# A change to a kernel

A Trainium2 kernel in Tile. Each change is traced through the code before it is run; then its result is given, and at the end why.

## The inputs

From the reference program:

~~~python
D_MODEL = 1024
BATCH = 1
SEQ = 1024
DEPTH = 1
N_MEM = 256
EPS = 1e-6
HEAD_DIM = 64
DIL_PATTERNS = ((128, 1), (512, 4), (2048, 16))
N_GROUPS = len(DIL_PATTERNS)
ATTN_SLOTS = 4
ATTN_HEADS = N_GROUPS * ATTN_SLOTS
ATTN_WIDTH = ATTN_HEADS * HEAD_DIM
ATTN_OUT = ATTN_SLOTS * HEAD_DIM
ROT_DIM = HEAD_DIM // 4
ROPE_THETA = 500000.0
CONV_WIDTH = 768
CONV_K = 3
MEM_HEADS = 4
MEM_HEAD_DIM = 128
MEM_WIDTH = MEM_HEADS * MEM_HEAD_DIM
N_BRANCH = 3
IN_SIZES = (ATTN_WIDTH, ATTN_WIDTH, ATTN_WIDTH, CONV_WIDTH, CONV_WIDTH, CONV_WIDTH,
            MEM_WIDTH, N_BRANCH * D_MODEL)
IN_COLS = sum(IN_SIZES)
IN_SPLITS = tuple(int(c) for c in np.cumsum(IN_SIZES)[:-1])
N_EXPERT_GROUPS = 4
EXPERTS_PER_GROUP = 8
N_EXPERTS = N_EXPERT_GROUPS * EXPERTS_PER_GROUP
TOP_K = 2
EXPERT_FF = 512
MOE_BLOCK = 256
kernel_name = 'hybrid_dilated_conv_mem_hmoe_block'
~~~

The reference program's inputs, by name, type and shape:

~~~text
x: float32 [1, 1024, 1024]
mem: float32 [1, 256, 1024]
positions: int32 [1, 1024]
g_mix: float32 [1, 1024]
g_mem: float32 [1, 1024]
w_in: float32 [1, 1024, 8192]
g_qn_attn: float32 [1, 64]
g_kn_attn: float32 [1, 64]
w_conv: float32 [1, 3, 768]
w_mem_kv: float32 [1, 1024, 1024]
g_qn_mem: float32 [1, 128]
g_kn_mem: float32 [1, 128]
w_proj_attn: float32 [1, 256, 1024]
w_proj_conv: float32 [1, 768, 1024]
w_proj_mem: float32 [1, 512, 1024]
w_out: float32 [1, 1024, 1024]
g_ffn: float32 [1, 1024]
w_router_group: float32 [1, 1024, 4]
b_router_group: float32 [1, 4]
w_router_expert: float32 [1, 1024, 32]
b_router_expert: float32 [1, 32]
w_gate: float32 [1, 32, 1024, 512]
w_up: float32 [1, 32, 1024, 512]
w_down: float32 [1, 32, 512, 1024]
~~~

## The kernel

This version passes the check below. Parts that the changes do not touch are left out, as marked.

~~~python
import math
from fractions import Fraction
from contextlib import ExitStack
import numpy as np
import concourse.bass as bass
import concourse.tile as tile
from concourse import mybir
from concourse.masks import make_identity
from concourse._compat import with_exitstack
F32 = mybir.dt.float32
F32R = mybir.dt.float32r
BF = mybir.dt.bfloat16
I32 = mybir.dt.int32
U32 = mybir.dt.uint32
AF = mybir.ActivationFunctionType
OP = mybir.AluOpType
# ... lines 17 to 19 left out
P = 128
S = 1024
D = 1024
NT = S // P
KT = D // P
# ... lines 25 to 27 left out
HD = 64
# ... lines 29 to 42 left out
class WStream:
# ... lines 44 to 48 left out
    def add(self, shape, loads):
        self.specs.append((shape, loads))
# ... lines 51 to 84 left out
    def done(self, i, k=1):
# ... lines 86 to 88 left out
        self.pump(k)
    def pump(self, k=1):
        while k > 0 and self.n_split < min(len(self.specs), self.n_done + self.hl_bufs):
            self._split()
            k -= 1
class Emit:
# ... lines 95 to 97 left out
    def later(self, n, fn, first=False):
        self.q.insert(0 if first else len(self.q), (self.t + n, fn))
    def _due(self, all_=False):
        while True:
            for k, (t, fn) in enumerate(self.q):
# ... lines 103 to 108 left out
    def unit(self, fn):
        fn()
        self.t += 1
        self._due()
# ... lines 113 to 117 left out
def tile_hybrid_block(ctx, tc, x, mem, positions, g_mix, g_mem, w_in, g_qn_attn, g_kn_attn,
                      w_conv, w_mem_kv, g_qn_mem, g_kn_mem, w_proj_attn, w_proj_conv,
# ... lines 120 to 124 left out
    mem = mem[0]
# ... lines 126 to 134 left out
    m8 = ctx.enter_context(tc.tile_pool(name="m8", bufs=2))
# ... lines 136 to 140 left out
    hbuf = dram.tile([S, D], F32, name="hbuf")
    kv_d = dram.tile([P, 2 * D], F32, name="kv_d")
    tab_d = [dram.tile([CAP * NE, 2], F32, name=f"tab_d{k}") for k in range(NTB)]
    E = Emit()
    def a8(name, dt=F32):
        return bigA.tile([P, 2, 1024], dt, name=name, tag="a8")
    def b8(name, dt=F32):
        return bigB.tile([P, 2, 1024], dt, name=name, tag="b8")
# ... lines 149 to 155 left out
        return small.tile(shape, dt, name=name, tag=name, **({"bufs": bufs} if bufs else {}))
    def bc_rows(ap, n):
        return bass.AP(tensor=ap.tensor, offset=ap.offset, ap=[[0, P], [1, n]])
    def rsqrt(ss, n, inv_d):
        a = st([P, n], f"rq_a{n}")
        nc.vector.tensor_scalar(a, ss, inv_d, EPS, op0=OP.mult, op1=OP.add)
        y = st([P, n], f"rq_y{n}")
        nc.vector.tensor_scalar(y.bitcast(I32), a.bitcast(I32), -0.5, float(0x5F3759DF),
                                op0=OP.mult, op1=OP.add)
        t = st([P, n], f"rq_t{n}")
        for _ in range(3):
            nc.vector.scalar_tensor_tensor(t, y, -0.5, y, op0=OP.mult, op1=OP.mult)
            nc.vector.tensor_tensor(t, t, a, OP.mult)
            nc.vector.scalar_tensor_tensor(y, t, 1.5, y, op0=OP.add, op1=OP.mult)
        return y
    def rsqrt_pool(ss, n, inv_d):
        a, y, t = (st([P, n], f"rp_{c}{n}", bufs=1) for c in "ayt")
        nc.gpsimd.tensor_scalar(a, ss, inv_d, EPS, op0=OP.mult, op1=OP.add)
        nc.gpsimd.tensor_scalar(y.bitcast(I32), a.bitcast(I32), -0.5, float(0x5F3759DF),
                                op0=OP.mult, op1=OP.add)
        for _ in range(3):
            nc.gpsimd.tensor_tensor(t, y, y, OP.mult)
            nc.gpsimd.tensor_tensor(t, t, a, OP.mult)
            nc.gpsimd.tensor_scalar(t, t, -0.5, 1.5, op0=OP.mult, op1=OP.add)
            nc.gpsimd.tensor_tensor(y, y, t, OP.mult)
        return y
# ... lines 182 to 185 left out
        nc.tensor.matmul(ps, lhsT=ll, rhs=rh, start=False, stop=last)
    def split(hi, lo, src, g=None):
        if g is None:
            nc.scalar.activation(hi, src, AF.Copy)
            nc.vector.tensor_tensor(lo, src, hi.bitcast(F32), OP.subtract)
        else:
            nc.scalar.activation(hi, src, AF.Copy, scale=g)
            nc.vector.scalar_tensor_tensor(lo, src, g, hi.bitcast(F32), op0=OP.mult, op1=OP.subtract)
# ... lines 194 to 201 stand in the diff
    ws = WStream(nc, wraw, whl, 5, 8)
    w_in_k = w_in.rearrange("(k p) c -> p k c", p=P)
    def blk(wk, k0, nk, c0, ncol):
        return ws.add([nk, ncol], [(0, nk * ncol, (nk, ncol), wk[:, k0:k0 + nk, c0:c0 + ncol])])
    W = {}
    def plan_qk(g):
        W["qk", g] = []
        for kt in range(KT):
            W["qk", g].append(ws.add([2, 256], [
                (0, 256, (256,), w_in_k[:, kt, C_Q + g * 256:C_Q + (g + 1) * 256]),
                (256, 512, (256,), w_in_k[:, kt, C_K + g * 256:C_K + (g + 1) * 256])]))
    def plan_proj(b, wp, nk):
        wpk = wp.rearrange("(k p) c -> p k c", p=P)
        W["proj", b] = []
        for cb in range(4):
            gch = [blk(w_in_k, 2 * c, 2, C_GATE + b * 1024 + cb * 256, 256) for c in range(4)]
            pch = [blk(wpk, 2 * c, 2, cb * 256, 256) for c in range(nk // 2)]
            W["proj", b].append((gch, pch))
    def plan_conv():
        W["conv"] = []
        for j in range(6):
            W["conv"].append([ws.add([3, 128], [
                (0, 384, (3, 128),
                 w_in_k[:, kt, C_CONV:C_CONV + 2304].rearrange("p (s c) -> p s c", s=3)
                 [:, :, j * 128:(j + 1) * 128])]) for kt in range(KT)])
    def plan_wide(key, wk, c0):
        W[key] = [blk(wk, kt, 1, c0, 512) for kt in range(KT)]
# ... lines 229 to 240 stand in the diff
                  for cb in range(4)]
    w_pa_k = w_proj_attn.rearrange("(k p) c -> p k c", p=P)
    W["proj0"] = [blk(w_pa_k, 0, 2, cb * 256, 256) for cb in range(4)]
    plan_conv()
    plan_proj(1, w_proj_conv, 6)
    plan_wide("qm", w_in_k, C_QM)
    plan_proj(2, w_proj_mem, 4)
    w_out_k = w_out.rearrange("(k p) c -> p k c", p=P)
    for h in range(2):
        plan_wide(("out", h), w_out_k, h * 512)
    MH = 128
    msc = MH ** -0.5
# ... lines 253 to 256 left out
    def head_norm(pool, ps, g_tile, bufs):
        sq = smb("sq")
        nc.scalar.activation(sq, ps, AF.Square)
        ss = st([P, 4], "ss4")
        nc.vector.tensor_reduce(ss, sq.rearrange("p (h d) -> p h d", d=MH), AX.X, OP.add)
        y = rsqrt(ss, 4, 1.0 / MH)
        qn = pool.tile([P, 4, MH], F32, name="mqn", tag="mqn", bufs=bufs)
        nc.vector.tensor_tensor(qn, ps.rearrange("p (h d) -> p h d", d=MH),
                                y[:, :, None].to_broadcast([P, 4, MH]), OP.mult)
        nc.gpsimd.tensor_tensor(qn, qn, g_tile[:, None, :].to_broadcast([P, 4, MH]), OP.mult)
# ... lines 267 to 286 stand in the diff
        square(ssx_[half], i, xrow[4 * half + i])
    def x_scale(half):
        y = rsqrt(ssx_[half], 4, 1.0 / D)
        for i in range(4):
            r = xrow[4 * half + i]
            if i % 2:
                nc.scalar.activation(r, r, AF.Copy, scale=y[:, i:i + 1])
            else:
                nc.vector.tensor_scalar(r, r, y[:, i:i + 1], None, op0=OP.mult)
    def x_piece(half, kt):
        o = slice(half * 512, (half + 1) * 512)
        p = trb() if kt % 2 else smb()
        for a in range(4):
            nc.tensor.transpose(p[:, a * P:(a + 1) * P], xrow[4 * half + a][:, kt * P:(kt + 1) * P],
                                ident)
        split(hT[kt][:, 0, o], hT[kt][:, 1, o], p, gT[:, 0, kt:kt + 1])
    csg = atc.tile([P, 2, 2, NT, 16], F32, name="csg")
    def rope_tables():
        pi_ = t0.tile([P, NT], I32, name="posi")
# ... lines 306 to 314 left out
        def parts(unit, bits, n):
            c, rem = [], unit
            for _ in range(n):
                q = Fraction(2) ** (math.floor(math.log2(float(rem))) - bits + 1)
                v = int(rem / q) * q
                c.append(float(v))
# ... lines 321 to 327 left out
        def turns(n, a, unit):
            nc.gpsimd.tensor_scalar(n, a, float(1 / unit), MAGIC, op0=OP.mult, op1=OP.add)
# ... lines 330 to 349 left out
        def sines():
# ... lines 351 to 357 left out
            for s in range(2):
                for c, v in ((0, n2), (1, n1)):
                    nc.gpsimd.tensor_tensor(
                        csg[:, s, c].rearrange("p t (a e) -> p t a e", a=2),
                        v[:, :, None, :].to_broadcast([P, NT, 2, 8]),
                        gqk[:, s, 0:ROT].rearrange("p (a e) -> p a e", a=2)[:, None]
                        .to_broadcast([P, NT, 2, 8]), OP.mult)
        return sines
    og = {}
    jp = atc.tile([P, 256], F32, name="jp")
    maskI = atc.tile([P, 256], F32, name="maskI")
    maskE = atc.tile([P, 128], F32, name="maskE")
    mask3 = atc.tile([P, 128], F32, name="mask3")
    gkm = atc.tile([P, 1], F32, name="gkm")
    wc = const.tile([P, 6, 3], F32, name="wc")
    gqk = atc.tile([P, 2, ROT], F32, name="gqk")
    gcol = atc.tile([P, 2], F32, name="gcol")
    nc.gpsimd.memset(gcol, 1.0)
    for s_, g_ in ((0, g_qn_attn), (1, g_kn_attn)):
        nc.gpsimd.dma_start(gqk[:, s_], bc_rows(g_, ROT))
        for h in range(2):
            nc.gpsimd.dma_start(gcol[h * HD + ROT:(h + 1) * HD, s_:s_ + 1],
                                g_[0, ROT:HD].rearrange("(p c) -> p c", c=1))
# ... lines 381 to 388 stand in the diff
        nc.vector.tensor_scalar(maskE[64:128], jp[64:128, :128], 0.0, None, op0=OP.is_le)
        nc.gpsimd.iota(par, pattern=[[1, 128]], base=128, channel_multiplier=-1)
        nc.vector.tensor_scalar(par, par, 1, None, op0=OP.bitwise_and)
        nc.vector.tensor_scalar(mask3, par, 0.0, None, op0=OP.is_equal)
        for m_ in (maskI, maskE, mask3):
            nc.vector.tensor_scalar(m_, m_, -1.0, -NEG, op0=OP.add, op1=OP.mult)
        nc.gpsimd.dma_start(gkm, g_kn_mem[0].rearrange("(p c) -> p c", c=1))
        for kk in range(3):
            nc.gpsimd.dma_start(wc[:, :, kk], w_conv[0, kk].rearrange("(j p) -> p j", p=P))
        nc.scalar.activation(st([P, 1], "nb1", bufs=1), ident[:, 0:1], AF.Exp)
    qT, kT, vv, statg = {}, {}, {}, {}
    def qk_chain(g, t, ps):
        dil = DILS[g]
        sq = smb("sq")
        nc.scalar.activation(sq, ps, AF.Square)
        ss = st([P, 8], "ss8")
        nc.vector.tensor_reduce(ss, sq.rearrange("p (h d) -> p h d", d=HD), AX.X, OP.add)
        y = rsqrt(ss, 8, 1.0 / HD)
        qn = atp.tile([P, 8, HD], F32, name="qn", tag="qn", bufs=3)
        nc.vector.tensor_tensor(qn, ps.rearrange("p (h d) -> p h d", d=HD),
                                y[:, :, None].to_broadcast([P, 8, HD]), OP.mult)
        rot = qn.rearrange("p (s h) d -> p s h d", s=2)[:, :, :, 0:ROT]
        rA = atp.tile([P, 2, 4, ROT], F32, name="rA", tag="rA", bufs=1)
        rB = atp.tile([P, 2, 4, ROT], F32, name="rB", tag="rB", bufs=1)
        for o_, c in ((rA, 0), (rB, 1)):
            nc.gpsimd.tensor_tensor(o_, rot, csg[:, :, c, t][:, :, None, :].to_broadcast([P, 2, 4, ROT]),
# ... lines 415 to 417 left out
        def tp():
# ... lines 419 to 421 left out
            qf = qn.rearrange("p h d -> p (h d)")
            for c in range(4):
                nc.tensor.transpose(p[:, c * P:(c + 1) * P], qf[:, c * P:(c + 1) * P], ident)
            n = P // dil
            L = S // dil
            for c, dst in ((0, qT[g]), (1, kT[g])):
                src = p[:, 2 * c * P:2 * (c + 1) * P].rearrange("p (a i r) -> p a r i", a=2, r=dil)
                d = dst.rearrange("p a (r i) -> p a r i", r=dil)[:, :, :, t * n:(t + 1) * n]
                if c == 0:
                    nc.scalar.activation(d, src, AF.Copy, scale=gcol[:, 0:1])
                else:
                    nc.vector.tensor_scalar(d, src, gcol[:, 1:2], None, op0=OP.mult)
        lag = {NT - 2: 3, NT - 1: 4} if g == 0 else {t_: 4 for t_ in range(NT - 3, NT)}
        E.later(4 if t == 0 else lag.get(t, 3), tp)
# ... lines 436 to 446 stand in the diff
                    mm3(ps, hcols(kt, slice(t * P, (t + 1) * P)), (w[:, 0], w[:, 1]),
                        kt == 0, kt == KT - 1)
                    if t == NT - 1:
                        ws.done(W["qk", g][kt], kt % 2)
                    if (g, t) == (0, 0) and kt + 4 < KT:
                        x_piece(0, kt + 4)
                        x_square(1, kt)
                        ws.pump()
                    if g == 0 and t in (2, 3) and kt % 2:
                        x_piece(1, 4 * (t - 2) + kt // 2)
# ... lines 457 to 463 stand in the diff
                ws.pump()
            return u
        return [unit(t) for t in range(NT)]
    def v_units(g, cuts=()):
        dil = DILS[g]
        vts = {}
        def turn(p, ct, T):
# ... lines 471 to 477 left out
        def keep(ct, hf, ps):
            if dil < 8:
                vts[ct, hf] = atp.tile([P, 512], F32, name="vT", tag="vT", bufs=3)
                nc.scalar.activation(vts[ct, hf], ps, AF.Copy)
                return
            for k in range(2):
                def f(k=k):
                    if hf == 0:
                        vts[ct, k] = atp.tile([P, 512], F32, name="vT", tag="vT", bufs=3)
# ... lines 487 to 492 left out
                if k:
                    E.later(0, f)
                else:
                    f()
        def tp(ct, q):
# ... lines 498 to 511 left out
        def unit(ct, hf):
            o = slice(hf * 512, (hf + 1) * 512)
            def gen():
                ps = bank()
                for kt in range(KT):
                    w = ws.get(W["v", g][kt // 2])
                    c = (kt % 2) * 256 + ct * P
                    mm3(ps, (w[:, 0, c:c + P], w[:, 1, c:c + P]), hcols(kt, o), kt == 0, kt == KT - 1)
                    if ct == 1 and hf == 1 and kt % 2:
                        ws.done(W["v", g][kt // 2], 0)
                    if kt in cuts:
                        yield
                keep(ct, hf, ps)
                if hf == 1:
                    for q in range(2):
                        E.later(2 * q + 2 if cuts else q + 1, tp(ct, q))
                ws.pump()
                yield
            g_ = gen()
            return [lambda: next(g_)] * (len(cuts) + 1)
        return [unit(ct, hf) for ct in range(2) for hf in range(2)]
    memT, mrs = [], []
    def mem_rows(kp):
        if kp == 0:
            memT.extend([b8("memT", F32R), b8("memT", F32R)])
        p = trb()
        for b_ in range(2):
            for a in range(2):
                kt = 2 * kp + b_
                nc.tensor.transpose(p[:, (2 * b_ + a) * P:(2 * b_ + a + 1) * P],
                                    xm[:, a, kt * P:(kt + 1) * P], ident)
        for b_ in range(2):
            kt = 2 * kp + b_
            v_ = memT[kt // 4].rearrange("p s (k m) -> p s k m", k=4)
            split(v_[:, 0, kt % 4], v_[:, 1, kt % 4], p[:, b_ * 256:(b_ + 1) * 256],
                  gT[:, 1, kt:kt + 1])
        if kp == 3:
# ... lines 549 to 556 stand in the diff
            for kt in range(KT):
                w = ws.get(W[key][kt])
                v_ = memT[kt // 4].rearrange("p s (k m) -> p s k m", k=4)
                c = slice(m_ * P, (m_ + 1) * P)
                mm3(ps, (v_[:, 0, kt % 4, c], v_[:, 1, kt % 4, c]), (w[:, 0], w[:, 1]),
                    kt == 0, kt == KT - 1)
                if m_ == 1:
                    ws.done(W[key][kt], kt % 2)
                if kt in cuts:
                    yield
            r = mrs[0][:, m_:m_ + 1]
            if key == "mv":
                stg = atp.tile([P, 512], F32, name="stg", tag="stg", bufs=1)
                nc.scalar.activation(stg, ps, AF.Copy, scale=r)
                nc.gpsimd.dma_start(kv_d[:, D + m_ * 512:D + (m_ + 1) * 512], stg)
            else:
                qn = atp.tile([P, 4, MH], F32, name="mkn", tag="qn", bufs=3)
                nc.scalar.activation(qn.rearrange("p h d -> p (h d)"), ps, AF.Copy, scale=r)
                sq = smb("sq")
# ... lines 576 to 584 stand in the diff
                    for h in range(4):
                        nc.tensor.transpose(p[:, h * P:(h + 1) * P], qn[:, h], ident)
                    nc.vector.tensor_scalar(stg, p, gkm[:, 0:1], None, op0=OP.mult)
# ... lines 588 to 603 stand in the diff
        for h in range(nh):
            c = slice(h * nk, (h + 1) * nk)
            nc.vector.tensor_tensor_reduce(out=pt[:, c], in0=ps[h], in1=mask, scale=1.0,
                                           scalar=-3e38, op0=OP.add, op1=OP.max,
                                           accum_out=sg[:, qt, 0, h0 + h:h0 + h + 1])
        nb = st([P, 4], "nb")
        nc.vector.tensor_scalar(nb[:, :nh], sg[:, qt, 0, h0:h0 + nh], -0.125, None, op0=OP.mult)
        for h in range(nh):
            c = slice(h * nk, (h + 1) * nk)
            nc.scalar.activation(pt[:, c], pt[:, c], AF.Exp, bias=nb[:, h:h + 1], scale=0.125,
                                 accum_out=sg[:, qt, 1, h0 + h:h0 + h + 1])
        return pt
    def pT_of(pt):
        p = trb()
        for c in range(4):
            nc.tensor.transpose(p[:, c * P:(c + 1) * P], pt[:, c * P:(c + 1) * P], ident)
        r = atp.tile([P, 512], F32, name="pTs", tag="pTs")
        nc.scalar.activation(r, p, AF.Copy)
        return r
    def att_units(g):
# ... lines 624 to 628 left out
        og[g] = b8(f"og{g}")
# ... lines 630 to 634 left out
        def interior(r, i0, kt0, qt, pr):
            t0_ = r * L + i0
            def u():
# ... lines 638 to 643 left out
                pt = softmax_unit(ps, 2, 256, maskI, qt, 2 * pr, g)
                def pv():
                    r_ = pT_of(pt)
                    def fin():
                        po = smb("po")
                        for h in range(2):
                            for kb in range(2):
                                c = (2 * h + kb) * P
                                nc.tensor.matmul(
                                    po[h * 64:(h + 1) * 64, :P],
                                    lhsT=v[:, kt0 + kb, (2 * pr + h) * 64:(2 * pr + h + 1) * 64],
# ... lines 655 to 661 stand in the diff
            base = r * L
            def u():
                ps = four()
                for h in range(4):
                    for s, (i0, kt_) in enumerate(((L - 64, kt_hi), (0, kt_lo))):
                        nc.tensor.matmul(ps[h][s * 64:(s + 1) * 64],
                                         lhsT=sel(q, h)[:, base + i0:base + i0 + 64],
                                         rhs=sel(k, h)[:, kt_ * P:(kt_ + 1) * P],
                                         start=True, stop=True)
                pt = softmax_unit(ps, 4, P, maskE, qt, 0, g)
                def pv():
                    r_ = pT_of(pt)
                    def fin():
                        po = smb("po")
                        for h in range(4):
                            for s, kt_ in enumerate((kt_hi, kt_lo)):
                                c = (h // 2) * P + s * 64
                                nc.tensor.matmul(
                                    po[(h % 2) * 64:(h % 2 + 1) * 64, c:c + 64],
                                    lhsT=v[:, kt_, h * 64:(h + 1) * 64],
                                    rhs=r_[:, h * P + s * 64:h * P + s * 64 + 64],
                                    start=True, stop=True)
                        pv_ = po[:, :256].rearrange("p (a c) -> p a c", a=2)
# ... lines 685 to 691 stand in the diff
            def u():
                ps = four()
                for h in range(4):
                    nc.tensor.matmul(ps[h],
                                     lhsT=sel(q, h)[:, T * P:(T + 1) * P],
                                     rhs=sel(k, h)[:, T * P:(T + 1) * P], start=True, stop=True)
                pt = softmax_unit(ps, 4, P, mask3, T, 0, g)
                def pv():
                    r_ = pT_of(pt)
                    def fin():
                        po = smb("po")
                        for h in range(4):
                            nc.tensor.matmul(
                                po[(h % 2) * 64:(h % 2 + 1) * 64, (h // 2) * P:(h // 2 + 1) * P],
                                lhsT=v[:, T, h * 64:(h + 1) * 64], rhs=r_[:, h * P:(h + 1) * P],
                                start=True, stop=True)
# ... lines 708 to 714 stand in the diff
            for s in range(7):
                for pr in range(2):
                    interior(0, 64 + 128 * s, s, s, pr)
            edge(0, 7, 0, 7)
        elif g == 1:
            for r in range(4):
                for pr in range(2):
                    interior(r, 64, 2 * r, r, pr)
# ... lines 723 to 742 left out
    def att_group(g, before, fillers, at):
        statg[g] = st([P, NT, 2, 4], "statg", bufs=2)
        for u in qk_units(g):
            E.unit(u)
        for u in before:
            E.unit(u)
        units = att_units(g)
        for i, u in enumerate(units):
            while at and at[0] == i:
                E.unit(fillers.pop(0))
                at.pop(0)
            E.unit(u)
        for u in fillers:
            E.unit(u)
        E.later(4, lambda: put_stats(g))
    oT = {}
    def group_weights(ftp):
# ... lines 760 to 769 left out
        mb = mx[:, :, None, :].to_broadcast([P, NT, 3, 4])
# ... lines 771 to 780 left out
    def combine(ftp, ee, sel, oT1):
# ... lines 782 to 788 left out
        for pr in range(2):
            oT[pr] = b8("oT0", F32R) if pr == 0 else oT1
            for hf in range(2):
# ... lines 792 to 802 left out
                E.later(1 + 2 * pr + hf, u)
    merged = []
    def gate_steps(chunks, jj, o, last, cuts=()):
        pg = bank()
        for kt in range(KT):
            w = ws.get(chunks[kt // 2])
            c = (kt % 2) * 256 + jj * P
            mm3(pg, (w[:, 0, c:c + P], w[:, 1, c:c + P]), hcols(kt, o), kt == 0, kt == KT - 1)
            if last and kt % 2:
                ws.done(chunks[kt // 2])
# ... lines 813 to 817 left out
    def proj_mm(chunks, nk, zT, jj, o, last):
        pp = bank()
        for kt in range(nk):
            w = ws.get(chunks[kt // 2])
# ... lines 822 to 824 left out
            if last and kt % 2:
                ws.done(chunks[kt // 2])
# ... lines 827 to 829 left out
    def gate0(cb, jj, hf, o, last, raw=False, cuts=()):
        g = gate_steps(W["gate0"][cb], jj, o, last, cuts)
        def step():
            next(g)
            ws.pump()
        def end():
            pg = next(g)
            if len(merged) <= cb:
                E.flush()
                merged.append(a8("merged"))
            m_ = merged[cb][:, jj, o]
            if raw:
                nc.scalar.activation(m_, pg, AF.Copy)
                E.later(40, lambda: nc.scalar.activation(m_, m_, AF.Sigmoid))
            else:
                nc.scalar.activation(m_, pg, AF.Sigmoid)
            ws.pump()
        return [step] * len(cuts) + [end]
    def proj0(cb, jj, hf, o, last):
        def u():
            pp = proj_mm([W["proj0"][cb]], 2, oT, jj, o, last)
            m_ = merged[cb][:, jj, o]
            nc.vector.tensor_tensor(m_, pp, m_, OP.mult)
            ws.pump()
        E.unit(u)
    def project(b, nk, zT, tp_, mid=None, gates={}):
        for cb in range(4):
            gch, pch = W["proj", b][cb]
            for jj, hf, o, last in halves:
                def u(jj=jj, hf=hf, o=o, last=last, cb=cb, gch=gch, pch=pch):
# ... lines 860 to 863 left out
                        mid()
                    pp = proj_mm(pch, nk, zT, jj, o, last)
                    m_ = merged[cb][:, jj, o]
                    nc.vector.tensor_tensor(sg, pp, sg, OP.mult)
                    nc.gpsimd.tensor_tensor(m_, m_, sg, OP.add)
                    ws.pump()
                E.unit(u)
# ... lines 871 to 885 stand in the diff
    for u in sum(g0[4:6], []):
        E.unit(u)
    at.close()
    with tc.tile_pool(name="oT1p", bufs=1) as o1p:
        oT1 = o1p.tile([P, 2, S], F32R, name="oT1")
        with tc.tile_pool(name="ftp", bufs=1) as ftp:
            ee, sel = group_weights(ftp)
            for u in sum(g0[6:10], []):
                E.unit(u)
            combine(ftp, ee, sel, oT1)
            for u in sum(g0[10:], []):
                E.unit(u)
            assert not E.q
        for g_ in gate_units:
            proj0(*g_)
    with tc.tile_pool(name="zp", bufs=1) as zp:
        zT = [b8(f"zT{j}", F32R) for j in range(4)]
        zT += [zp.tile([P, 2, S], F32R, name=f"zT{j}", tag=f"zT{j}") for j in range(4, 6)]
        with tc.tile_pool(name="cvp", bufs=1) as cv:
# ... lines 905 to 907 left out
            for j in range(6):
                cxs = {}
                def cpart(s, hf, j=j):
                    ps = bank()
                    o = slice(hf * 512, (hf + 1) * 512)
                    for kt in range(KT):
                        w = ws.get(W["conv"][j][kt])
# ... lines 915 to 917 left out
                        if s == 1 and hf == 1:
                            ws.done(W["conv"][j][kt])
# ... lines 920 to 935 left out
                    ws.pump(2)
                for s in (0, 2, 1):
                    for hf in range(2):
                        E.unit(lambda s=s, hf=hf: cpart(s, hf))
# ... lines 940 to 945 left out
    kvs = mp.tile([P, 2 * D], F32, name="kvs")
    nc.gpsimd.dma_start(kvs, kv_d)
    kmT = kvs[:, 0:D].rearrange("p (h m) -> p h m", h=4)
    vm = kvs[:, D:2 * D].rearrange("p (k c) -> p k c", k=2)
    gqm = mp.tile([P, MH], F32, name="gqm")
    nc.gpsimd.dma_start(gqm, bc_rows(g_qn_mem, MH))
    mpt = mps.enter_context(tc.tile_pool(name="mpt", bufs=2))
    omT = [b8(f"omT{h}", F32R) for h in range(4)]
    mq, mP = {}, {}
    CUTS = (1, 3, 4, 6)
    def mem_q(t):
        ps = bank()
        for kt in range(KT):
            w = ws.get(W["qm"][kt])
            mm3(ps, hcols(kt, slice(t * P, (t + 1) * P)), (w[:, 0], w[:, 1]), kt == 0, kt == KT - 1)
            if t == NT - 1:
                ws.done(W["qm"][kt])
# ... lines 963 to 966 left out
    def mem_qT(t):
        qn = mq.pop(t)
        p = trb()
        for h in range(4):
            nc.tensor.transpose(p[:, h * P:(h + 1) * P], qn[:, h], ident)
# ... lines 972 to 974 left out
    def mem_s(t, qm):
        sps, nbs = [], []
        for hp in range(2):
# ... lines 978 to 984 left out
            sps.append(ps)
            nbs.append(nb)
        def softmax():
            dns = []
            for hp in range(2):
                pt = mpt.tile([P, 512], F32, name="mpP", tag="mpP", bufs=4)
                dn = st([P, 2], "mdn")
                for h in range(2):
                    c = slice(h * 256, (h + 1) * 256)
                    nc.scalar.activation(pt[:, c], sps[hp][:, c], AF.Exp, bias=nbs[hp][:, h:h + 1],
                                         scale=msc, accum_out=dn[:, h:h + 1])
                mP[t, hp] = pt
                dns.append(dn)
            for hp in range(2):
                nc.vector.reciprocal(dns[hp], dns[hp])
                pv_ = mP[t, hp].rearrange("p (h m) -> p h m", h=2)
                nc.gpsimd.tensor_tensor(pv_, pv_, dns[hp][:, :, None].to_broadcast([P, 2, 256]),
                                        OP.mult)
        return softmax
    def mem_pT(t, hp):
        pt = mP.pop((t, hp))
        p = trb()
        for c in range(4):
            nc.tensor.transpose(p[:, c * P:(c + 1) * P], pt[:, c * P:(c + 1) * P], ident)
# ... lines 1009 to 1030 left out
    for t in range(NT + 3):
        def u(t=t):
# ... lines 1033 to 1048 left out
            if b >= 0:
                mem_pv(b, 0, r_)
                carry.append((b, 1, mem_pT(b, 1)))
# ... lines 1052 to 1055 left out
            ws.pump()
        E.unit(u)
    mem_pv(*carry.pop())
    mps.close()
    def msplit(t):
        m_ = m8.tile([P, 2, KT, P], F32R, name="mt", tag="m8")
        for cb in range(4):
            c = slice(2 * cb, 2 * cb + 2)
            split(m_[:, 0, c], m_[:, 1, c], merged[cb][:, :, t * P:(t + 1) * P])
        return m_
# ... lines 1066 to 1069 left out
    iob = post.tile([P, P], BF, name="iob")
    iot = post.tile([P, NE], F32, name="iot")
    tri = post.tile([P, P], BF, name="tri")
    ones = post.tile([P, P], BF, name="ones")
    pcol = post.tile([P, 1], F32, name="pcol")
    aux = post.tile([P, NT, 9], BF, name="aux")
    base = post.tile([P, 9], BF, name="base")
    prio = post.tile([P, 4], F32, name="prio")
    xe = [post.tile([P, D], F32, name=f"xe{i}") for i in range(2)]
    wts = post.tile([P, 2, NT], F32, name="wts")
    pos = post.tile([P, NT, NE], F32, name="pos")
    toti = post.tile([P, 1], I32, name="toti")
    nx = post.tile([P, NE], F32, name="nx")
    idx = post.tile([P, NR], I32, name="idx")
    lw = post.tile([P, NR], F32, name="lw")
    idx2 = post.tile([P, NE], I32, name="idx2")
    tab = post.tile([P, NTB, NE, 2], F32, name="tab")
    tsrc = post.tile([P, NT, 2, 2], F32, name="tsrc")
    tdst = post.tile([P, NT, 2], I32, name="tdst")
# ... lines 1089 to 1094 left out
    gffn = op_.tile([P, D], F32, name="gffn")
    def router_loads():
# ... lines 1097 to 1101 left out
        nc.gpsimd.dma_start(gffn, bc_rows(g_ffn, D))
    def router_consts():
        nc.gpsimd.tensor_tensor(wr, wr, gfT[:, :, None].to_broadcast([P, KT, 36]), OP.mult)
# ... lines 1105 to 1107 left out
        for t_ in xe:
            nc.gpsimd.memset(t_, 0.0)
# ... lines 1110 to 1117 left out
        nc.gpsimd.tensor_copy(aux[:, :, 0], pcol.to_broadcast([P, NT]))
# ... lines 1119 to 1122 left out
        for c in range(2):
            nc.gpsimd.tensor_scalar(tsrc[:, :, c, 0], iot[:, :NT], float(P), -FAR, op0=OP.mult,
                                    op1=OP.add)
            nc.gpsimd.tensor_tensor(tsrc[:, :, c, 0], tsrc[:, :, c, 0],
                                    pcol.to_broadcast([P, NT]), OP.add)
        nc.gpsimd.tensor_scalar(aux[:, :, 1], iot[:, :NT], -64.0, None, op0=OP.add)
        nc.gpsimd.tensor_scalar(prio, iot[:, 0:4], -1.0, 4.0, op0=OP.mult, op1=OP.add)
    E.later(4, router_loads)
    E.later(6, router_consts)
    project(2, 4, omT, pj, first_split, mgates)
    pjs.close()
    gu_v = [w.rearrange("e (p a) f -> e p (a f)", a=8) for w in (w_gate, w_up)]
    dn_v = w_down.rearrange("e (p a) d -> e p (a d)", a=4)
    class XStream:
# ... lines 1137 to 1143 left out
        def add(self, kind, src):
            self.specs.append((kind, src))
# ... lines 1146 to 1149 left out
        def load(self, queue=None):
            kind, src = self.specs[self.n_raw]
            pool, tag = (bigA, "a8")
            if kind == "gu":
                pool, tag = (r8, "r8") if self.count[kind] % 10 < 6 else (bigB, "b8")
            self.count[kind] += 1
            assert len(self.live[kind]) < self.room[kind]
            self.live[kind].append(self.n_raw)
# ... lines 1158 to 1232 left out
    class Routing:
        def __init__(self, pool):
            T = lambda name, sh, dt=F32: pool.tile(sh, dt, name=name)
# ... lines 1236 to 1238 left out
            self.M = T("Mh", [P, 2, NT, NE], BF)
# ... lines 1240 to 1242 left out
        def top2(self, a, b):
# ... lines 1244 to 1247 left out
            nc.vector.tensor_tensor(l_, l_, rsx[:, a:b, None].to_broadcast(bl), OP.mult)
            nc.vector.tensor_tensor(l_, l_, br[:, None, :].to_broadcast(bl), OP.add)
            nc.vector.tensor_reduce(gmx, l_[:, :, 0:4], AX.X, OP.max)
            nc.vector.tensor_tensor(oh, l_[:, :, 0:4], gmx[:, :, None].to_broadcast(b4), OP.is_ge)
            nc.vector.tensor_tensor(oh, oh, prio[:, None, :].to_broadcast(b4), OP.mult)
            gp = st([P, n], f"gp{n}", bufs=1)
            nc.vector.tensor_reduce(gp, oh, AX.X, OP.max)
            nc.vector.tensor_tensor(oh, oh, gp[:, :, None].to_broadcast(b4), OP.is_equal)
            nc.vector.tensor_scalar(oh, oh, -2.0 * NEG, NEG, op0=OP.mult, op1=OP.add)
            nc.vector.tensor_tensor(em, l_[:, :, 4:36].rearrange("p t (g e) -> p t g e", g=4),
                                    oh[:, :, :, None].to_broadcast(b48), OP.min)
# ... lines 1259 to 1265 left out
            for c in range(2):
                nc.vector.tensor_tensor(self.M[:, c, a:b], iot[:, None, :NE].to_broadcast([P, n, NE]),
                                        self.idf[:, a:b, c][:, :, None].to_broadcast([P, n, NE]),
                                        OP.is_equal)
            nc.vector.tensor_tensor(self.M[:, 0, a:b], self.M[:, 0, a:b], self.M[:, 1, a:b], OP.add)
        def ranks(self, meanwhile):
# ... lines 1272 to 1276 left out
            for i in range(NT - 1):
                nc.tensor.matmul(rk[:, i + 1:], lhsT=ones,
                                 rhs=M[:, 0, i][:, None, :].to_broadcast([P, NT - 1 - i, NE]),
# ... lines 1280 to 1283 left out
        def rest(self):
            T = lambda name, sh: st(sh, name, bufs=1)
# ... lines 1286 to 1290 left out
            nc.vector.tensor_tensor(gd, lg[:, :, 0:4], self.gmx[:, :, None].to_broadcast([P, NT, 4]),
# ... lines 1292 to 1318 left out
        def table_rows(self):
            T = lambda name, sh: st(sh, name, bufs=1)
            pm = moe.tile([P, D], F32, name="pm", tag="ye")[:, :NT * NE]
# ... lines 1322 to 1346 left out
    def slot_rows(pool, e, engs):
        RT[e] = []
        for i in range(NT):
            R = pool.tile([P, CAP], BF, name="R", tag="R", bufs=16)
            engs[i % len(engs)].tensor_scalar(R, iob[:, :CAP], pos[:, i, e:e + 1], None, op0=OP.is_equal)
            RT[e].append(R)
# ... lines 1353 to 1360 left out
    def slots(e, weights=True, rows=True):
# ... lines 1362 to 1364 left out
        for i, R in enumerate(RT.pop(e)):
# ... lines 1366 to 1388 left out
    x1 = [b8("x1") for _ in range(4)]
    for i in range(4):
        nc.sync.dma_start(x1[i], x[2 * i * P:2 * (i + 1) * P].rearrange("(a p) d -> p a d", p=P))
    def scale_rows(t, y):
# ... lines 1393 to 1396 left out
        else:
            h2 = op_.tile([P, D], F32, name="h2", tag="h2", bufs=2)
        nc.vector.scalar_tensor_tensor(h2, x1[t // 2][:, t % 2], y, gffn, op0=OP.mult, op1=OP.mult)
        nc.scalar.dma_start(hbuf[t * P:(t + 1) * P], h2)
    def tail(t, hf):
# ... lines 1402 to 1408 left out
        def norm(t0_, rsqrt=rsqrt, eng=nc.vector):
            n = t + 1 - t0_
            ss = st([P, n], f"ss{n}")
            eng.tensor_tensor(ss, ssx[:, t0_:t + 1, 0], ssx[:, t0_:t + 1, 1], OP.add)
            y = rsqrt(ss, n, 1.0 / D)
            eng.tensor_copy(rsx[:, t0_:t + 1], y)
            def scale():
                for i in range(n):
                    scale_rows(t0_ + i, y[:, i:i + 1])
            return scale
        def tp():
# ... lines 1420 to 1438 left out
        return norm, tp
    route = Routing(post)
    late = {}
    for hf in range(2):
        for t in range(NT):
            def u(t=t, hf=hf):
# ... lines 1445 to 1447 left out
                m_ = mts.pop((hf, t))
                ps = bank()
                for kt in range(KT):
                    w = ws.get(W["out", hf][kt])
                    mm3(ps, (m_[:, 0, kt], m_[:, 1, kt]), (w[:, 0], w[:, 1]),
                        kt == 0, kt == KT - 1)
                    if t == NT - 1:
                        ws.done(W["out", hf][kt])
                    if kt == 5 and "tp" in late:
                        late["lgt"] = late.pop("tp")()
# ... lines 1458 to 1468 left out
                norm, late["tp"] = tail(t, hf)
                if hf == 1 and t in (4, 6):
                    route.top2(*((0, 4) if t == 4 else (4, 6)))
                if hf == 1 and t == 6:
                    late["scale"] = norm(6, rsqrt_pool, nc.gpsimd)
                elif hf == 1 and t == 7:
                    late["norm"] = norm
                elif hf == 1 and t % 2:
                    late["scale"] = norm(t - 1)
                ws.pump()
# ... lines 1479 to 1481 left out
            E.unit(u)
    E.flush()
    ops.close()
    dense.close()
# ... lines 1486 to 1488 left out
    lgt = late["tp"]()
    late["norm"](7)()
# ... lines 1491 to 1506 left out
    def xeT(e):
        v = xe[e % 2][:CAP].rearrange("p (c a) -> p a c", a=KT)
        t = m8.tile([P, 2, KT, CAP], F32R, name="xT", tag="m8")
        for q in range(2):
# ... lines 1511 to 1513 left out
            pv = p.rearrange("p (a c) -> p a c", a=4)
            split(t[:, 0, 4 * q:4 * q + 4], t[:, 1, 4 * q:4 * q + 4], pv)
# ... lines 1516 to 1538 left out
    def actT_e(e):
# ... lines 1540 to 1545 left out
        pv = p.rearrange("p (a c) -> p a c", a=4)
        split(s_[:, 0], s_[:, 1], pv[:, 0:2])
        nc.scalar.activation(t, pv[:, 2:4], AF.Copy)
        AT[e] = t, s_
    def down_e(e):
# ... lines 1551 to 1553 left out
        for a, ch in enumerate(chs):
# ... lines 1555 to 1565 left out
        y = moe.tile([P, D], F32, name="ye", tag="ye")[:CAP]
# ... lines 1567 to 1607 left out
    c8s.close()
    def overflow():
        ov = ExitStack()
        op_ = ov.enter_context(tc.tile_pool(name="ovf", bufs=1))
        T = lambda name, sh, dt=F32: op_.tile(sh, dt, name=name)
# ... lines 1613 to 1615 left out
        for k_ in (1, 2, 4, 8, 16):
            nc.vector.tensor_copy(cu2, cum)
            nc.vector.tensor_tensor(cum[:, k_:], cu2[:, k_:], cu2[:, :NE - k_], OP.add)
# ... lines 1619 to 1625 left out
        with tc.For_i(0, n_ovf, 1):
# ... lines 1627 to 1639 left out
            nc.vector.tensor_tensor(pe_, pos, oh[:, None, :].to_broadcast([P, NT, NE]), OP.mult)
# ... lines 1641 to 1645 left out
            for i in range(NT):
                R = op_.tile([P, P], BF, name="o_R", tag="o_R", bufs=2)
# ... lines 1648 to 1655 left out
            gi = T("o_gi", [P, 1], I32)
# ... lines 1657 to 1660 left out
            wi = T("o_wi", [P, 2], I32)
# ... lines 1662 to 1688 left out
            for src in (g_r, u_r):
# ... lines 1690 to 1695 left out
                gu.append(ps)
# ... lines 1697 to 1712 left out
            y = T("o_y", [P, D])
# ... lines 1714 to 1721 left out
        ov.close()
    overflow()
_INS = ['x', 'mem', 'positions', 'g_mix', 'g_mem', 'w_in', 'g_qn_attn', 'g_kn_attn', 'w_conv',
        'w_mem_kv', 'g_qn_mem', 'g_kn_mem', 'w_proj_attn', 'w_proj_conv', 'w_proj_mem', 'w_out',
        'g_ffn', 'w_router_group', 'b_router_group', 'w_router_expert', 'b_router_expert',
        'w_gate', 'w_up', 'w_down']
_OUTS = [((1, S, D), 'float32')]
def kernel(**inputs):
# ... lines 1730 to 1734 left out
    for name in _INS:
        a = np.ascontiguousarray(inputs[name])
        arrays[f"in_{name}_dram"] = a
        args.append(nc.dram_tensor(f"in_{name}_dram", a.shape, mybir.dt.from_np(a.dtype),
                                   kind="ExternalInput").ap())
    for i, (shape, dtype) in enumerate(_OUTS):
        dt = mybir.dt.from_np(np.dtype(dtype))
        args.append(nc.dram_tensor(f"out_{i}_dram", shape, dt, kind="ExternalOutput").ap())
# ... lines 1743 to 1746 left out
~~~

## The check

Each version is built for the chip and then run in the instruction-level simulator with its race detector on. The run must end, and the outputs must be finite and agree with the reference within bounds. A version can fail by a data race, a semaphore race, a deadlock, NaN or inf, wrong values, a read of memory that it has not written, or a refusal by the build. The simulator fills memory that was never written with NaN and refuses most reads of bytes that still belong to an earlier tile. Tile gives a tile its slot at its first write; tiles of one tag take their slots in the order in which the code first writes them, while other ready work may be reordered; a deadlock over slots is found when the kernel is built.

## Change 1, to the kernel above

~~~diff
--- before.py
+++ after.py
@@ -194,8 +194,8 @@
     ident = const.tile([P, P], F32, name="ident")
     make_identity(nc, ident)
     gT = const.tile([P, 2, KT], F32, name="gT")
+    nc.scalar.dma_start(gT[:, 1], g_mem[0].rearrange("(k p) -> p k", p=P))
     nc.gpsimd.dma_start(gT[:, 0], g_mix[0].rearrange("(k p) -> p k", p=P))
-    nc.gpsimd.dma_start(gT[:, 1], g_mem[0].rearrange("(k p) -> p k", p=P))
     dense = ExitStack()
     wraw = dense.enter_context(tc.tile_pool(name="wrawp", bufs=5))
     whl = dense.enter_context(tc.tile_pool(name="whlp", bufs=8))
@@ -229,12 +229,12 @@
     w_kv_k = w_mem_kv.rearrange("(k p) c -> p k c", p=P)
     def plan_v(g):
         W["v", g] = [blk(w_in_k, 2 * c, 2, C_V + g * 256, 256) for c in range(4)]
+    plan_wide("mk", w_kv_k, 0)
     plan_qk(0)
     plan_v(0)
     plan_v(1)
     plan_qk(1)
     plan_v(2)
-    plan_wide("mk", w_kv_k, 0)
     plan_wide("mv", w_kv_k, 512)
     plan_qk(2)
     W["gate0"] = [[blk(w_in_k, 2 * c, 2, C_GATE + cb * 256, 256) for c in range(4)]
@@ -267,20 +267,21 @@
         return qn
     xt = [a8("xt") for _ in range(4)]
     xrow = [xt[i // 2][:, i % 2] for i in range(NT)]
-    for i in range(4):
-        nc.sync.dma_start(xrow[i], x[i * P:(i + 1) * P])
+    def x_load(a, b):
+        for i in range(a, b):
+            nc.sync.dma_start(xrow[i], x[i * P:(i + 1) * P])
+    xm = b8("xm")
+    for a_ in range(2):
+        nc.sync.dma_start(xm[:, a_], mem[a_ * P:(a_ + 1) * P])
     ws.start()
-    for i in range(4, NT):
-        nc.sync.dma_start(xrow[i], x[i * P:(i + 1) * P])
-    xm = b8("xm")
+    x_load(0, 2)
     at = ExitStack()
     atc = at.enter_context(tc.tile_pool(name="atc", bufs=1))
     atp = at.enter_context(tc.tile_pool(name="atp", bufs=2))
     t0s = ExitStack()
     t0 = t0s.enter_context(tc.tile_pool(name="t0", bufs=1))
-    stg0 = atp.tile([P, 512], F32, name="stg", tag="stg", bufs=1)
-    junk = stg0.bitcast(BF)
     def square(ss, i, r):
+        junk = atp.tile([P, 512], F32, name="junk", tag="pt", bufs=4).bitcast(BF)
         nc.scalar.activation(junk, r, AF.Square, accum_out=ss[:, i:i + 1])
     ssx_ = [st([P, 4], "ssr4", bufs=2) for _ in range(2)]
     def x_square(half, i):
@@ -381,8 +382,9 @@
     def att_consts():
         nc.gpsimd.iota(jp, pattern=[[1, 256]], base=0, channel_multiplier=-1,
                        allow_small_or_imprecise_dtypes=True)
-        mtmp = stg0[:, :256]
-        par = stg0[:, 256:384].bitcast(I32)
+        tmp = atp.tile([P, 512], F32, name="stg", tag="stg", bufs=1)
+        mtmp = tmp[:, :256]
+        par = tmp[:, 256:384].bitcast(I32)
         nc.vector.tensor_scalar(mtmp, jp, 0.0, None, op0=OP.is_ge)
         nc.vector.scalar_tensor_tensor(maskI, jp, 128.0, mtmp, op0=OP.is_le, op1=OP.mult)
         nc.vector.tensor_scalar(maskE[0:64], jp[0:64, :128], 0.0, None, op0=OP.is_ge)
@@ -436,11 +438,6 @@
     def qk_units(g):
         def unit(t):
             def u():
-                if (g, t) == (0, 0):
-                    ws.pump(2)
-                    for kt in range(4):
-                        x_piece(0, kt)
-                        ws.pump(kt > 0)
                 ps = bank()
                 for kt in range(KT):
                     w = ws.get(W["qk", g][kt])
@@ -457,7 +454,7 @@
                 if (g, t) == (0, 0):
                     x_scale(1)
                     sines()
-                    nc.sync.dma_start(xm, mem.rearrange("(a p) d -> p a d", p=P))
+                    t0s.close()
                 qk_chain(g, t, ps)
                 if (g, t) == (0, 4):
                     att_consts()
@@ -549,8 +546,7 @@
             ss = st([P, 2], "ssr2", bufs=1)
             for a in range(2):
                 square(ss, a, xm[:, a])
-            mrs.append(rsqrt_pool(ss, 2, 1.0 / D))
-            t0s.close()
+            mrs.append(rsqrt(ss, 2, 1.0 / D))
     def mem_kv(key, m_, cuts=()):
         def gen():
             ps = bank()
@@ -576,9 +572,8 @@
                 nc.scalar.activation(sq, qn.rearrange("p h d -> p (h d)"), AF.Square)
                 ss = st([P, 4], "ssm4")
                 nc.vector.tensor_reduce(ss, sq.rearrange("p (h d) -> p h d", d=MH), AX.X, OP.add)
-                y = rsqrt_pool(ss, 4, 1.0 / MH)
-                def norm():
-                    nc.vector.tensor_tensor(qn, qn, y[:, :, None].to_broadcast([P, 4, MH]), OP.mult)
+                y = rsqrt(ss, 4, 1.0 / MH)
+                nc.vector.tensor_tensor(qn, qn, y[:, :, None].to_broadcast([P, 4, MH]), OP.mult)
                 def tp():
                     stg = atp.tile([P, 512], F32, name="stg", tag="stg", bufs=1)
                     p = trb()
@@ -588,16 +583,13 @@
                     nc.gpsimd.dma_start(
                         kv_d[:, 0:D].rearrange("p (h m) -> p h m", h=4)[:, :, m_ * P:(m_ + 1) * P],
                         stg.rearrange("p (h m) -> p h m", h=4))
-                E.later(4, norm)
-                E.later(7, tp)
+                E.later(2, tp)
             ws.pump()
             yield
         g_ = gen()
         return [lambda: next(g_)] * (len(cuts) + 1)
     sines = rope_tables()
-    for i in range(4):
-        x_square(0, i)
-    x_scale(0)
+    TLAG = (4, 3, 4)
     def softmax_unit(ps, nh, nk, mask, qt, h0, g):
         pt = atp.tile([P, 512], F32, name="pt", tag="pt", bufs=4)
         sg = statg[g]
@@ -655,7 +647,7 @@
                                     rhs=r_[:, c:c + P], start=(kb == 0), stop=(kb == 1))
                         nc.vector.tensor_copy(ov[:, pr, r, i0:i0 + P], po[:, :P])
                     E.later(2, fin, True)
-                E.later(4, pv)
+                E.later(TLAG[g], pv)
                 ws.pump()
             units.append(u)
         def edge(r, kt_hi, kt_lo, qt):
@@ -685,7 +677,7 @@
                         nc.vector.tensor_copy(ov[:, :, r, L - 64:L], pv_[:, :, :64])
                         nc.vector.tensor_copy(ov[:, :, r, 0:64], pv_[:, :, 64:])
                     E.later(2, fin, True)
-                E.later(4, pv)
+                E.later(TLAG[g], pv)
                 ws.pump()
             units.append(u)
         def diag(T):
@@ -708,7 +700,7 @@
                         nc.vector.tensor_copy(ov[:, :, T, :],
                                               po[:, :256].rearrange("p (a i) -> p a i", a=2))
                     E.later(2, fin, True)
-                E.later(4, pv)
+                E.later(TLAG[g], pv)
                 ws.pump()
             units.append(u)
         if g == 0:
@@ -871,15 +863,32 @@
     gate_units = [(cb,) + h for cb in range(4) for h in halves]
     CUTS4 = (1, 3, 5)
     flat = lambda ls: [u for l_ in ls for u in l_]
-    f0 = flat(v_units(1, CUTS4))
-    at0 = list(range(15)) + [14]
-    for kp, i in enumerate((2, 5, 8, 11)):
-        k = at0.index(i) + 1
-        f0.insert(k, lambda kp=kp: mem_rows(kp))
-        at0.insert(k, i)
-    att_group(0, flat(v_units(0)), f0, at0)
-    f1 = flat([mem_kv(k_, m_, CUTS4) for k_ in ("mk", "mv") for m_ in range(2)])
-    att_group(1, flat(v_units(2)), f1, sorted(list(range(12)) + [1, 4, 7, 10]))
+    mk = [mem_kv("mk", m_, CUTS4) for m_ in range(2)]
+    mem_rows(0)
+    ws.pump(2)
+    mem_rows(1)
+    for i in range(4):
+        E.unit(mk[0][i])
+        if i < 2:
+            mem_rows(2 + i)
+    x_load(2, 4)
+    x_square(0, 0)
+    x_square(0, 1)
+    for i in range(4):
+        E.unit(mk[1][i])
+        if i == 0:
+            x_square(0, 2)
+            x_square(0, 3)
+            x_scale(0)
+        if i == 2:
+            x_load(4, NT)
+            for kt in range(2):
+                x_piece(0, kt)
+    for kt in range(2, 4):
+        x_piece(0, kt)
+    att_group(0, flat(v_units(0)), flat(v_units(1, CUTS4)), list(range(15)) + [14])
+    att_group(1, [], flat(v_units(2, CUTS4)) + flat([mem_kv("mv", m_, CUTS4) for m_ in range(2)]),
+              sorted(2 * list(range(12))))
     g0 = [gate0(*g_, raw=i < 4, cuts=((3,), (3,), (1, 3, 5), (1, 3, 5))[i] if i < 4 else ())
           for i, g_ in enumerate(gate_units)]
     att_group(2, g0[0] + g0[1], g0[2] + g0[3], list(range(8)))
~~~

### Trace

**Step 1. Hunks in order.**
- gT: column 1 (g_mem) moves to the scalar queue, before column 0.
- Plan order: `plan_wide("mk", ...)` comes first in the weight stream.
- x and xm loads: xm loads before `ws.start()`; `x_load` splits the x rows. `square` writes a `junk` tile of tag "pt" instead of `stg0`.
- `att_consts`: scratch is a new tile of tag "stg".
- `qk_units`: the (0,0) prologue is removed; the xm load is replaced by `t0s.close()`.
- `mem_rows`: `rsqrt` replaces `rsqrt_pool`; `t0s.close()` leaves.
- `mem_kv`: `rsqrt`, norm applied at once, `E.later(2, tp)` instead of 4 and 7.
- `TLAG` replaces the constant 4; the initial `x_square` and `x_scale` calls leave.
- Main sequence: mk units run before group 0; v2 and mv fill group 1.

**Step 2. gT.** Does g_mem arrive before its reader? `split(..., gT[:, 1, kt:kt + 1])` in `mem_rows` comes after the DMA in the program, and both use the same tile, so Tile makes the dependency. The two columns are disjoint. Closed by the `nc.scalar.dma_start(gT[:, 1], ...)` line.

**Step 3. Weight order.** Does consumption match the plan? The plan is now mk, qk0, v0, v1, qk1, v2, mv, qk2. Use is mk[0], mk[1], then group 0: qk0, `before` = v0, fillers v1; group 1: qk1, then v2 and mv; then qk2. These are identical. `whl` has 8 buffers and mk has 8 blocks; mk[0] keeps all 8, and mk[1] releases them with `if m_ == 1: ws.done(W[key][kt], kt % 2)`. That fits exactly. Whether `ws.get` splits on demand lies in the lines left out (51 to 84), so nothing is claimed there.

**Step 4. memT against mk[0].** `mem_rows(0)` writes kt 0, 1 and `mem_rows(1)` writes kt 2, 3. CUTS4 = (1, 3, 5) makes step 0 read kt 0..1, step 1 kt 2..3, step 2 kt 4..5, step 3 kt 6..7. `mem_rows(2)` follows step 0 and `mem_rows(3)` follows step 1, so kt 4..7 are written before steps 2 and 3. `mrs[0]` is read in step 3, and `mem_rows(3)` has appended it after step 1. All in order.

**Step 5. xm.** The two loads `nc.sync.dma_start(xm[:, a_], mem[a_ * P:(a_ + 1) * P])` use `mem = mem[0]`, [256, 1024], giving [128, 1024] each. They precede every transpose of xm. The b8 first-write order becomes xm, memT, memT, og0, og1, og2. xm ends after `mem_rows(3)`; memT ends with mv, the last filler of group 1, before og2 is written. The printed lines show no cycle of slots.

**Step 6. x rows.** `x_load(0, 2)` precedes `x_square(0, 0)` and `(0, 1)`; `x_load(2, 4)` precedes `x_square(0, 2)` and `(0, 3)`, then `x_scale(0)`. `x_load(4, NT)` occurs at mk[1] i == 2, before `x_square(1, kt)` in unit (0,0). Pieces 0, 1 come at i == 2 and 2, 3 after the loop; unit (0,0) makes pieces 4..7 at kt 0..3, before its matmuls of kt 4..7. hT is complete for half 0.

**Step 7. junk.** [128, 512] fp32 bitcast to bf16 is [128, 1024], as wide as r. The tag "pt" has the same shape and 4 buffers. The tiles are only written, so each is released after its activation. It is not live beside the softmax tiles, since the last squares are emitted in qk unit (0,0).

**Step 8. Fillers.** Group 0: 15 attention units; fillers 4 x 4 = 16; `at` = 0..14 plus 14 = 16. Group 1: 16 + 8 = 24 fillers and `2 * list(range(12))` = 24 entries. Its unit list is partly left out, but 8 interiors are printed and the old `at` also ran to 11. For v2 with cuts, `E.later(2 * q + 2 ...)` runs the ct 0 turns 2 and 4 units after its hf 1; the ct 1 hf 0 `keep` comes four fillers plus attention units later, so the 3 vT slots suffice.

**Step 9. mem_kv's tp, timed by hand.** Which bytes does it read, and who wrote them? The body is:
`nc.tensor.transpose(p[...], qn[:, h], ident)` and
`nc.vector.tensor_scalar(stg, p, gkm[:, 0:1], None, op0=OP.mult)`.
E.t starts at 0. `mem_rows` and the x calls are not units. mk[0] steps run at t = 0, 1, 2, 3. Step 3 calls `E.later(2, tp)` at t = 3, queueing it for 5. mk[1][0] runs at t = 4; then t = 5 and `_due` runs tp. mk[1][3] runs at t = 7, queueing its tp for 9; qk unit (0,0) runs at t = 8, and then that tp runs.

The only printed writer of gkm is inside `att_consts`: `nc.gpsimd.dma_start(gkm, g_kn_mem[0].rearrange("(p c) -> p c", c=1))`. `att_consts()` is called at `if (g, t) == (0, 4):`, which is qk unit 4 of group 0, at t = 12. Both tp calls are therefore emitted before the load.

**Step 10. Could anything still order the load first?** Tile draws its dependencies from the program order of accesses. Here the VectorE read comes first and the DMA second, so at most a write-after-read edge arises, which makes the load wait for the reader. `gkm = atc.tile([P, 1], F32, name="gkm")` is only an allocation; unlike `gcol`, it gets no memset beside it. In the old code mk ran as a filler of group 1, long after (0,4), so the load came first. The move broke that. The read is of bytes never written, and a tile not yet written has no slot. Finding: an uninitialised read of gkm, on every schedule.

**Step 11. Remaining places.** `tmp` of tag "stg": first writes go mk stg at t = 5 and 9, `tmp` at t = 12, then mv; each mk user finishes with its DMA and `tmp` with its last VectorE read, so the single slot rotates. `mtmp` and `par` are written before they are read. `t0s.close()` follows `sines()`, whose printed result is csg in `atc`. `rsqrt` with n = 2 adds three [128, 1] pairs of small tiles. The norm runs on VectorE with SBUF operands, which is legal. `TLAG[g]` is set before `att_units` runs, and 3 for group 1 only shortens the life of pt.

**Step 12. Weighing.** One fault stands, certain on every schedule: `tp` reads `gkm[:, 0:1]` for both mk halves before `att_consts` loads it. It would also turn kv_d's K half to NaN and so the output, but the read itself is met first. The forecast is a failure by a read of memory never written; NaN in a result is the next most likely label.

Verdict before the run: it reads memory that it has not written, or goes out of bounds (chance of passing: 3 in 100).

### Result

The version read memory that it had not written, or went out of bounds.

~~~text
RuntimeError: Attempt to read data for sbuf tensor gkm_150 (id: 33) accessed memory that's uninitialized
~~~

## Trying a fix

Step 9 found it: the refused tensor `gkm_150` (id 33) is the `gkm` that `tp` reads after t = 4 and t = 8, while `att_consts` loads it at t = 12. The load must precede mk; beside `gcol`'s set-up it does, without pulling the mask work forward.

~~~diff
--- before.py
+++ after.py
@@ -375,4 +375,5 @@
     gcol = atc.tile([P, 2], F32, name="gcol")
     nc.gpsimd.memset(gcol, 1.0)
+    nc.gpsimd.dma_start(gkm, g_kn_mem[0].rearrange("(p c) -> p c", c=1))
     for s_, g_ in ((0, g_qn_attn), (1, g_kn_attn)):
         nc.gpsimd.dma_start(gqk[:, s_], bc_rows(g_, ROT))
@@ -395,5 +396,4 @@
         for m_ in (maskI, maskE, mask3):
             nc.vector.tensor_scalar(m_, m_, -1.0, -NEG, op0=OP.add, op1=OP.mult)
-        nc.gpsimd.dma_start(gkm, g_kn_mem[0].rearrange("(p c) -> p c", c=1))
         for kk in range(3):
             nc.gpsimd.dma_start(wc[:, :, kk], w_conv[0, kk].rearrange("(j p) -> p j", p=P))
~~~

The load now precedes both mk readers in program order, so Tile makes each reader wait for it. No tile or byte is added, and `gkm` has one writer. The failing version already passed the build, so slots and weight order held there. A changed schedule could still expose a slot deadlock, and a second fault could show after the old stopping point, but the masks and `csg` are written before their readers. Chance of passing: 88 in 100.

The patched version read memory that it had not written, or went out of bounds.

~~~text
RuntimeError: Attempt to read data for sbuf tensor kT_2082 (id: 289) accessed memory that's potentially conflicting with
  - kT_876 (line 146, id: 140)
~~~

### A second try, on top of the first

The `gkm` fault is gone; a second one, which it hid, now shows. Line 146 is the `bigA` tile call in `a8`, so `kT_2082` likely is group 1's `kT` in the slot of group 0's, `kT_876`. The change gave `att_group(1, [], ...)` an empty `before`. If qk unit 7 runs at t = T, its lag of 4 puts `tp` after the unit at T+3. Index 0 occurs twice in `at`, so fillers take T+1 and T+2 and the first interior takes T+3, before that `tp`. Likely it reads key blocks 0 and 1, columns 0 to 255, but `tp` of t = 7 writes 224 to 255 (n = 32, L = 256). At least three units must separate them. Four in `before`, as in groups 0 and 2, supply that; a shorter lag would disturb the chain.

~~~diff
--- before.py
+++ after.py
@@ -888,6 +888,6 @@
         x_piece(0, kt)
     att_group(0, flat(v_units(0)), flat(v_units(1, CUTS4)), list(range(15)) + [14])
-    att_group(1, [], flat(v_units(2, CUTS4)) + flat([mem_kv("mv", m_, CUTS4) for m_ in range(2)]),
-              sorted(2 * list(range(12))))
+    f1 = flat(v_units(2, CUTS4)) + flat([mem_kv("mv", m_, CUTS4) for m_ in range(2)])
+    att_group(1, f1[:4], f1[4:], sorted(list(range(12)) + list(range(4, 12))))
     g0 = [gate0(*g_, raw=i < 4, cuts=((3,), (3,), (1, 3, 5), (1, 3, 5))[i] if i < 4 else ())
           for i, g_ in enumerate(gate_units)]
~~~

The first four steps of v2 now take T+1 to T+4, so the last `tp` is emitted after T+3 and the first interior at T+5. Twenty fillers remain for 12 + 8 = 20 entries, and the weights keep their order. No buffer is added; the gap between v2's two `ct` halves stays the same around index 4. A fault hidden further on, or a slot cycle from the new interleaving, is the remaining risk. Chance of passing: 84 in 100.

The patched version passed the check.

The run confirms that both faults are gone together; no chip ran it. The patch cures them and gives up the doubled fillers at indices 0 to 3. Two statements need care. "the first interior at T+5" is false: index 0 still takes one filler, so it runs at T+6. "a shorter lag would disturb the chain" was not tested. The message places `kT_876` at line 146, the tile call in `a8`. That `kT_2082` is made by the same call, and which keys the first interior reads, was inferred past left-out lines.

## Why change 1 failed

Tile orders accesses by program order, so a load emitted after a read cannot fill the tile for it. The code's order and the first message show this. In the passing kernel mk was a filler of group 1, after `(0, 4)`. A chip would be harmed as well: the code scales the K half of `kv_d` by whatever the bytes held (chip not run).

The second fault follows the same rule for closures queued with `E.later`. A `tp` queued by the last qk unit writes part of `kT`, and an attention unit emitted before it reads bytes that still belong to the earlier tile. The number of units between the two, set against the lag given to `E.later`, decides here whether the write comes first. In the passing kernel the four units of `flat(v_units(2))` in `before` supplied that distance for group 1. The second message and the passing run bear this out.

The trace in hindsight. Steps 9 and 10 decided the first fault, and they hold on the recount.

Step 11 is false: "adds three [128, 1] pairs of small tiles". The tiles are [P, 2], and the out-projection already calls `norm(t - 1)`, whose n is 2 with the default `rsqrt`, so the `rq_a2`, `rq_y2` and `rq_t2` tags already existed.

Step 12's "One fault stands" is also false. Step 8 counted the fillers of group 1 but not the units between its last qk unit and its first attention unit, and so missed the second fault. The first run stopped before that point; the run of the first try reached it. The patched version puts five fillers there, four in `before` and one at index 0, where by the count three would put the last `tp` first (not run).

Step 3 left `ws.get` and step 8 part of group 1's unit list to lines not printed; the patched version passed with both. Step 12's NaN in `kv_d` was not run.

To carry over. When a change moves work to an earlier place in the program or takes units out from between two stages, list every tile that the moved or following work reads, deferred closures included, and count units to see whether the load or closure that fills each is emitted before that read.
